# A change to a kernel

A Trainium2 kernel in raw Bass. Each change is traced through the code before it is run; then its result is given, and at the end why.

## The inputs

From the reference program:

~~~python
D_MODEL = 1024
BATCH = 1
SEQ = 256
DEPTH = 2
N_EVEN = (DEPTH + 1) // 2
N_ODD = DEPTH // 2
N_SUB = 3
RMS_EPS = 1e-6
FFN_RES = 0.5
D_FF = ((8 * D_MODEL // 3 + 127) // 128) * 128
POOL_WINDOWS = (2, 4, 8, 16)
POOL_GROUPS = len(POOL_WINDOWS)
POOL_DIM = D_MODEL // 2
POOL_GROUP_DIM = POOL_DIM // POOL_GROUPS
D_SSM = D_MODEL
SSD_HEADDIM = 64
SSD_HEADS = D_SSM // SSD_HEADDIM
SSD_GROUPS = 2
D_STATE = 128
CONV_K = 4
CONV_DIM = D_SSM + 2 * SSD_GROUPS * D_STATE
SSD_CHUNK = 128
IN_AB = POOL_DIM + D_SSM + CONV_DIM + SSD_HEADS
OUT_AB = POOL_DIM + D_SSM
MLA_HEADS = 16
QK_NOPE = 64
QK_ROPE = 32
V_DIM = 64
Q_LORA = 768
KV_LORA = 256
IN_MLA = Q_LORA + KV_LORA + QK_ROPE
ROPE_THETA = 10000.0
Q_BLOCK = 128
DEPTH_2 = 1
MEM_LEN = 256
HEAD_DIM = 64
N_HEADS = D_MODEL // HEAD_DIM
N_KV_GROUPS = 4
HEADS_PER_GROUP = N_HEADS // N_KV_GROUPS
CMP_BLOCK = 32
CMP_STRIDE = 16
SEL_BLOCK = 64
SEL_TOP_N = 16
WINDOW = 512
SEL_Q_CHUNK = 16
CONV_CH = D_MODEL
CONV_WIDTH = 31
def setup_inputs(seed=0):
    out = dict(first_inputs(seed))
    for name, value in second_inputs(seed + 1).items():
        if name != "x":
            out[name + "_2"] = value
    return out
def setup_inputs(seed=0):
    import zlib
    import numpy as np
    out = dict(_drawn_inputs(seed))
    spreads = {}
    factors = {'pool_scale': 6.117,
     'ssd_conv_b': 7.591,
     'ssd_d': 8.0,
     'ssd_norm_g': 4.305,
     'mla_q_norm_g': 8.0,
     'mla_kv_norm_g': 8.0,
     'norm_mix_g_2': 6.385,
     'conv_dw_b_2': 11.392,
     'conv_ln_g_2': 23.351,
     'conv_ln_b_2': 21.917,
     'cmp_pos_2': 3.568,
     'norm_x_g_2': 168.146,
     'norm_ffn_g_2': 11.502,
     'final_norm_g_2': 22.836}
    for name, (base, spread) in spreads.items():
        noise = np.random.default_rng([zlib.crc32(name.encode()), seed]).standard_normal(out[name].shape)
        drawn = base * np.exp(spread * noise) if base else spread * noise
        out[name] = __import__('jax').numpy.asarray(drawn.astype(out[name].dtype))
    for name, factor in factors.items():
        out[name] = (out[name] * factor).astype(out[name].dtype)
    return out
~~~

## The kernel

This version passes the check below. Parts that the changes do not touch are left out, as marked.

~~~python
from contextlib import ExitStack
import math
import numpy as np
import concourse.bass as bass
from concourse import mybir
F32 = mybir.dt.float32
F32R = mybir.dt.float32r
I32 = mybir.dt.int32
ALU = mybir.AluOpType
ACT = mybir.ActivationFunctionType
AX = mybir.AxisListType.X
P = 128
D = 1024
L = 256
QT = L // P
# ... lines 16 to 19 left out
EPS = 1e-6
NEG = -1e30
BLK = 1024
RING = 6
# ... lines 24 to 34 left out
def offsets(table):
    at, out = 0, {}
    for name, width in table:
# ... lines 38 to 46 left out
def build(nc, a):
    n_stream = N_BLOCKS
    ctx = ExitStack()
    with ctx:
# ... lines 51 to 57 left out
            def up(self, by=1):
                self.n += by
                return by
        raw = sb("raw", [P, RING, BLK])
        w_hi = sb("w_hi", [P, RING, BLK], F32R)
        w_lo = sb("w_lo", [P, RING, BLK], F32R)
        x = sb("resid", [P, QT, D])
        t_hi = sb("t_hi", [P, 12, L], F32R)
        t_lo = sb("t_lo", [P, 12, L], F32R)
        tmp = sb("tmp", [P, 2, 512])
        act_s = sb("act_s", [P, 2, 512])
        g_hi = sb("g_hi", [P, 2, L], F32R)
        g_lo = sb("g_lo", [P, 2, L], F32R)
# ... lines 71 to 75 left out
        grow = sb("grow", [P, D])
        cact = sb("cact", [P, KT])
        biasc = sb("biasc", [P, QT, 16, HEADS])
        st = sb("st", [P, 64])
# ... lines 80 to 82 left out
        AW = 16464
        arena = sb("arena", [P, AW])
        ps = [ctx.enter_context(nc.psum_tensor(f"ps{i}", [P, 512], F32)) for i in range(8)]
# ... lines 86 to 103 left out
        ident = cs("ident")
        V, A, T, G = Count("vector_steps"), Count("scalar_steps"), Count("tensor_steps"), Count("pool_steps")
        landed = [sem(f"block_landed{i}") for i in range(RING)]
        pair_bias = [sem(f"pair_bias_landed{i}") for i in range(3)]
        hi_done, lo_done, used = sem("block_hi_done"), sem("block_lo_done"), sem("block_used")
# ... lines 109 to 112 left out
        diag_made, row_summed, row_kept = sem("gate_diagonal_made"), sem("gate_row_summed"), sem("gate_row_kept")
# ... lines 114 to 117 left out
        block = ctx.enter_context(nc.Block())
        E, VE, TE, GE = nc.scalar, nc.vector, nc.tensor, nc.gpsimd
        blocks = {"pe": 0, "hi": 0, "lo": 0}
# ... lines 121 to 138 left out
            def _(act):
                split_hi(act, h)
            @block.vector
            def _(dve):
                split_lo(dve, h)
# ... lines 144 to 269 left out
        def normalize(src, dst, src_ready, landed_first=None):
            pooled = {}
            halves = (slice(0, 512), slice(512, 1024))
            for q in range(QT):
                @block.scalar
                def _(act):
# ... lines 276 to 278 left out
                    for f, fs in enumerate(halves):
                        act.wait_ge(V.sem, src_ready[q, f])
                        E.activation(dst(q)[:, fs], src(q)[:, fs], ACT.Square, scale=1.0 / 32,
                                       accum_out=st[:, 2 * q + f:2 * q + f + 1]).then_inc(A.sem, A.up())
                @block.gpsimd
                def _(pool):
                    pool.wait_ge(A.sem, A.n)
                    GE.tensor_scalar(st[:, 8 + q:9 + q], st[:, 2 * q:2 * q + 1], st[:, 2 * q + 1:2 * q + 2], EPS,
                                       ALU.add, ALU.add).then_inc(G.sem, G.up())
                    pool.wait_ge(G.sem, G.n)
                    GE.tensor_tensor(st[:, 16 + q:17 + q], st[:, 8 + q:9 + q], st[:, 60:61], ALU.pow).then_inc(G.sem, G.up())
                pooled[q] = G.n
            @block.vector
            def _(dve):
                for q in range(QT):
                    dve.wait_ge(G.sem, pooled[q])
                    for f, fs in enumerate(halves):
                        VE.tensor_scalar(dst(q)[:, fs], src(q)[:, fs], st[:, 16 + q:17 + q], None, ALU.mult).then_inc(V.sem, V.up())
                        src_ready[q, f] = V.n
        XN = AW - 2048
        first_norm = {(q, f): V.n for q in range(QT) for f in range(2)}
        for c in range(PRE):
            @block.vector
            def _(dve):
                if c == 0:
                    dve.wait_ge(first_in.sem, first_in.n)
                    dve.wait_ge(A.sem, A.n)
                mod_products(dve, c, range(KT), first=c == 0)
            @block.tensor
            def _(pe):
                if c == 0:
                    pe.wait_ge(first_in.sem, first_in.n)
                mod_turn(pe, c, first=c == 0)
            @block.vector
            def _(dve):
                mod_add(dve, c)
            if c == 0:
                @block.scalar
                def _(act):
                    for half in range(2):
                        mod_load(act, half, 3)
                bias_tables()
            if c == 1:
                normalize(lambda q: x[:, q, :], lambda q: ar(XN, QT, D)[:, q, :], first_norm, landed_first=inputs)
                for _i in range(2):
                    next_split()
        @block.scalar
# ... lines 326 to 339 stand in the diff
                @block.scalar
                def _(act):
                    act.wait_ge(V.sem, V.n)
                    act.wait_ge(A.sem, A.n)
                    for q in range(QT):
                        for s, (b, e) in enumerate(segs):
                            E.activation(dst(q)[:, b:e], src(q)[:, b:e], ACT.Square,
                                           accum_out=st[:, q * n + s:q * n + s + 1]).then_inc(A.sem, A.up())
                @block.vector
                def _(dve):
                    dve.wait_ge(A.sem, A.n)
                    for q in range(QT):
                        for s, (b, e) in enumerate(segs):
                            i = q * n + s
                            VE.tensor_scalar(st[:, 8 + i:9 + i], st[:, i:i + 1], 1.0 / (e - b), EPS,
                                               ALU.mult, ALU.add).then_inc(V.sem, V.up())
                @block.gpsimd
                def _(pool):
                    pool.wait_ge(V.sem, V.n)
                    GE.tensor_tensor(st[:, 16:16 + 2 * n], st[:, 8:8 + 2 * n],
                                       st[:, 60:61].to_broadcast([P, 2 * n]), ALU.pow).then_inc(G.sem, G.up())
                @block.vector
                def _(dve):
                    dve.wait_ge(G.sem, G.n)
                    for q in range(QT):
                        for s, (b, e) in enumerate(segs):
                            i = q * n + s
                            VE.tensor_scalar(dst(q)[:, b:e], src(q)[:, b:e], st[:, 16 + i:17 + i], None, ALU.mult).then_inc(V.sem, V.up())
                        for f in range(2):
                            src_ready[q, f] = V.n
                src = dst
            def pair_slot(kt):
                return (tmp if kt < 4 else act_s)[:, (kt // 2) % 2, :]
# ... lines 373 to 379 stand in the diff
                else:
                    place = 4 + kt if kt < 4 else 6 + kt % 2
                lo = L if by_tokens and kt >= 6 else 0
                return ps[place][:, lo:lo + L]
            def transpose_tile(kt, qs):
                @block.tensor
                def _(pe):
                    if kt == 0 and qs[0] == 0:
                        pe.wait_ge(A.sem, entry[1])
                    if mods_before and kt == (5 if by_tokens else 3) and qs[0] == 0:
                        pe.wait_ge(mod_added, mods_before)
                    prior = kt - 2
                    if kt >= (6 if by_tokens else 4) and qs[-1] == QT - 1:
                        if prior % 2 == 0:
                            pe.wait_ge(V.sem, emptied[prior])
                        else:
# ... lines 396 to 402 stand in the diff
            def empty_tile(kt):
                bank, slot = in_bank(kt), pair_slot(kt)[:, (kt % 2) * L:(kt % 2 + 1) * L]
                if kt % 2 == 0:
                    @block.vector
                    def _(dve):
                        dve.wait_ge(T.sem, turned_at[kt])
                        dve.wait_ge(A.sem, entry[1])
                        if done and kt == 0:
                            dve.wait_ge(V.sem, entry[0])
                        if scale is None:
                            VE.tensor_copy(slot, bank).then_inc(V.sem, V.up())
                        elif shift is None:
                            VE.tensor_scalar(slot, bank, scale(kt), None, ALU.mult).then_inc(V.sem, V.up())
                        else:
                            VE.tensor_scalar(slot, bank, scale(kt), shift(kt), ALU.mult, ALU.add).then_inc(V.sem, V.up())
                    emptied[kt] = V.n
                else:
                    @block.scalar
                    def _(act):
                        act.wait_ge(T.sem, turned_at[kt])
                        act.wait_ge(V.sem, entry[0])
                        if scale is None:
                            E.activation(slot, bank, ACT.Copy).then_inc(A.sem, A.up())
                        elif shift is None:
                            E.activation(slot, bank, ACT.Copy, scale=scale(kt)).then_inc(A.sem, A.up())
                        else:
                            E.activation(slot, bank, ACT.Identity, scale=scale(kt), bias=shift(kt)).then_inc(A.sem, A.up())
# ... lines 430 to 434 left out
                def _(act):
                    act.wait_ge(V.sem, emptied[kt])
                    act.wait_ge(A.sem, emptied[kt + 1])
                    E.activation(hi2, src2, ACT.Copy).then_inc(A.sem, A.up())
# ... lines 439 to 444 left out
                def _(dve):
                    dve.wait_ge(A.sem, hi_step[kt])
                    VE.tensor_tensor(lo2, src2, hi2.bitcast(F32), ALU.subtract).then_inc(V.sem, V.up())
# ... lines 448 to 462 left out
        def split_T(src, kt, n):
            @block.scalar
            def _(act):
                act.wait_ge(V.sem, V.n)
                act.wait_ge(T.sem, T.n)
                act.wait_ge(used, blocks["pe"])
                E.activation(t_hi[:, kt:kt + n, :].rearrange("p a b -> p (a b)"), src, ACT.Copy).then_inc(A.sem, A.up())
            @block.vector
            def _(dve):
                dve.wait_ge(A.sem, A.n)
                VE.tensor_tensor(t_lo[:, kt:kt + n, :].rearrange("p a b -> p (a b)"), src,
                                   t_hi[:, kt:kt + n, :].rearrange("p a b -> p (a b)").bitcast(F32), ALU.subtract).then_inc(V.sem, V.up())
            for k in range(kt, kt + n):
                kt_ready[k] = (V.n, A.n)
        rows_made = [0]
        gate_diag = ar(AW - 1024, KT, P)
        def gate_start(kind):
            rows_made[0] += 1
            @block.vector
            def _(dve):
# ... lines 483 to 485 left out
                dve.wait_ge(mod_added, min(N_MOD, kind[0] // 4 + 2))
                if rows_made[0] > 1:
                    dve.wait_ge(row_kept, rows_made[0] - 1)
# ... lines 489 to 491 left out
        def gate_products(pe):
            pe.wait_ge(diag_made, rows_made[0])
            for k in range(2):
                last = TE.matmul(ps[6 + k][:, :], cs("ones"),
                                 gate_diag[:, 4 * k:4 * k + 4, :].rearrange("p a b -> p (a b)"), start=True, stop=True)
            last.then_inc(row_summed, 1)
        def gate_keep(act, kind):
            act.wait_ge(row_summed, rows_made[0])
            E.activation(grow[:, 0:512], ps[6][:, :], ACT.Copy, scale=float(kind[1]))
            E.activation(grow[:, 512:1024], ps[7][:, :], ACT.Copy, scale=float(kind[1])).then_inc(row_kept, 1)
        def triple(out, xh, xl, wh, wl, w_first, start, stop):
            for i, (xx, ww) in enumerate(((xh, wh), (xl, wh), (xh, wl))):
                lhs, rhs = (ww, xx) if w_first else (xx, ww)
                last = TE.matmul(out, lhs, rhs, start=start and i == 0, stop=stop and i == 2)
            return last
        def rows_product(n_kt, width, kt0=0, kind=None, put_off=False, chained=False, tile_of=None):
            tile = tile_of or (lambda k: kt0 + k)
            per = BLK // width
            hv = (width + 511) // 512
            wd = min(width, 512)
            n_blk = -(-n_kt // per)
            fresh = turned["at"] == (V.n, A.n)
# ... lines 514 to 519 stand in the diff
                def _(pe):
# ... lines 521 to 549 stand in the diff
                    for _ in group:
                        next_split()
                if kind is not None and group[0] == 1:
                    gate_start(kind)
                if kind is not None and group[0] == 3:
                    @block.tensor
                    def _(pe):
                        gate_products(pe)
# ... lines 558 to 564 stand in the diff
            blocks["pe"] += 1
            s = h % RING
            fresh = turned["at"] == (V.n, A.n)
            turned["at"] = (V.n, A.n + 1) if fresh else (0, 0)
            @block.tensor
            def _(pe):
                if not fresh:
                    pe.wait_ge(V.sem, V.n)
                    pe.wait_ge(A.sem, A.n)
                pe.wait_ge(lo_done, h + 1)
                for k in range(KT):
                    if fresh:
                        pe.wait_ge(V.sem, kt_ready[k][0])
                        pe.wait_ge(A.sem, kt_ready[k][1])
                    ws = slice(k * n, (k + 1) * n)
                    last = triple(bank[0:n, 0:L], t_hi[:, k, :], t_lo[:, k, :], w_hi[:, s, ws], w_lo[:, s, ws], True,
# ... lines 581 to 584 left out
            def _(act):
                act.wait_ge(T.sem, T.n)
                act.wait_ge(used, blocks["pe"])
                act.wait_ge(V.sem, V.n)
                E.activation(tmp[0:n, 0, 0:L], bank[0:n, 0:L], ACT.Copy).then_inc(A.sem, A.up())
            acc_free[0] = acc_free[1] = (V.n, A.n)
        def keep_rows(keep):
            for q in range(QT):
# ... lines 593 to 599 stand in the diff
                    keep(q)
                acc_free[q] = (acc_free[q][0], A.n)
            pay_splits()
        def narrow_turn(n, bank):
            @block.tensor
            def _(pe):
                pe.wait_ge(A.sem, A.n)
                for q in range(QT):
                    last = TE.transpose(bank[:, q * n:(q + 1) * n], tmp[0:n, 0, q * P:(q + 1) * P], ident[0:n, 0:n])
                last.then_inc(T.sem, T.up())
        def columns_product(n_tiles, evac, chained=False):
            fresh = turned["at"] == (V.n, A.n)
            for pair in range(n_tiles // 2):
                bank = ps[4 + pair % 2]
                for half in range(2):
# ... lines 615 to 618 left out
                    def _(pe):
                        if half == 0:
                            if pair >= 2 or chained:
# ... lines 622 to 626 left out
                        pe.wait_ge(lo_done, h + 1)
                        wv_hi = w_hi[:, s, :].rearrange("p (k c) -> p k c", c=P)
                        wv_lo = w_lo[:, s, :].rearrange("p (k c) -> p k c", c=P)
                        for k in range(KT):
                            if pair == 0 and half == 0 and fresh:
                                pe.wait_ge(V.sem, kt_ready[k][0])
                                pe.wait_ge(A.sem, kt_ready[k][1])
# ... lines 634 to 651 left out
        def ffn(call, n_mod, mod0, residual, next_mod=None):
            h0 = blocks["pe"]
# ... lines 654 to 656 left out
            fresh = turned["at"] == (V.n, A.n)
            def slot(j):
                return (h0 + j) % RING
            def pe_body(pe, i, first, last_body, mod):
                for t in range(2):
                    for which in range(2):
                        j = 2 * t + which
                        pe.wait_ge(lo_done, h0 + j + 1 + RING * i)
                        if which == 0 and not (first and call == 0):
                            pe.wait_ge(gated, hb + 2 * i + (t - 1))
                        wh = w_hi[:, slot(j), :].rearrange("p (k c) -> p k c", c=P)
                        wl = w_lo[:, slot(j), :].rearrange("p (k c) -> p k c", c=P)
                        for k in range(KT):
                            if first and j == 0 and fresh:
                                pe.wait_ge(V.sem, kt_ready[k][0])
                                pe.wait_ge(A.sem, kt_ready[k][1])
                            last = triple(ps[4 + t][:, which * L:(which + 1) * L], t_hi[:, k, :], t_lo[:, k, :],
                                          wh[:, k, :], wl[:, k, :], True, k == 0, k == KT - 1)
                        last.then_inc(used, 1)
                        if last_body and t == 0 and which == 0 and residual is not None:
                            gate_products(pe)
# ... lines 678 to 697 stand in the diff
                                mod_turn(pe, mod)
                    return
                for t in range(2):
                    j = 4 + t
                    pe.wait_ge(lo_done, h0 + j + 1 + RING * i)
                    pe.wait_ge(gate_lo, hb + t + 1 + 2 * i)
                    for q in range(QT):
                        qs = slice(q * P, (q + 1) * P)
                        for f in range(2):
                            fs = slice(f * 512, (f + 1) * 512)
                            last = triple(ps[2 * q + f][:, :], g_hi[:, t, qs], g_lo[:, t, qs],
                                          w_hi[:, slot(j), fs], w_lo[:, slot(j), fs], False,
                                          first and t == 0, last_body and t == 1)
                    last.then_inc(used, 1)
                    if t == 0 and mod is not None:
                        mod_turn(pe, mod)
            def hi_next(act, i, j, static):
                h = h0 + j + RING
# ... lines 716 to 723 left out
                E.activation(w_hi[:, s, :], raw[:, s, :], ACT.Copy).then_inc(hi_done, 1)
            def lo_next(dve, i, j, static):
# ... lines 726 to 733 left out
                VE.tensor_tensor(w_lo[:, s, :], raw[:, s, :], w_hi[:, s, :].bitcast(F32),
                                 ALU.subtract).then_inc(lo_done, 1)
            def act_body(act, i, static, mod, more):
                for t in range(2):
# ... lines 738 to 740 left out
                    act.wait_ge(used, h0 + 2 * t + 2 + RING * i)
# ... lines 742 to 802 left out
            if n_mod:
                blocks["hi"] = h0 + RING
                emit(0, 1, with_mod)
                if n_mod == FG:
                    emit(1, FG - 1, with_mod)
                    if residual is not None:
                        gate_start(residual)
                    emit(FG - 1, FG, with_mod)
                else:
                    emit(1, n_mod - 1, with_mod)
                    emit(n_mod - 1, n_mod, with_mod)
                    for i in range(n_mod, FG):
                        if i == FG - 1 and residual is not None:
                            gate_start(residual)
                        emit(i, i + 1, no_mod)
            else:
                emit(0, 1, no_mod)
                emit(1, FG - 1, no_mod)
                if residual is not None:
                    gate_start(residual)
                emit(FG - 1, FG, no_mod)
            blocks["pe"] = h0 + FG * RING
            blocks["hi"] = min(n_stream, h0 + FG * RING + RING - 2)
            owed[0] = 2
            if next_mod is not None:
                mod_first(next_mod, place_free=True)
            add_residual(residual)
# ... lines 830 to 853 stand in the diff
                        x_ready[q, f] = V.n
        def norm_x(gain, mods=None, ready=None, mods_before=0):
            if mods is not None:
                sh, sc = mods
                @block.vector
                def _(dve):
# ... lines 860 to 863 left out
                    VE.scalar_tensor_tensor(out=sg[:, :], in0=modc[:, sc:sc + 8], scalar=1.0, in1=gain(0, 8),
                                              op0=ALU.add, op1=ALU.mult).then_inc(V.sem, V.up())
                turn(lambda q: x[:, q, :], KT, [(0, D)], lambda k: sg[:, k:k + 1], lambda k: modc[:, sh + k:sh + k + 1],
                     dst=lambda q: ar(XN, QT, D)[:, q, :], ready=ready or dict(x_ready), done=ready is not None,
                     mods_before=mods_before)
            else:
                turn(lambda q: x[:, q, :], KT, [(0, D)], lambda k: gain(k, 1), None,
                     dst=lambda q: ar(XN, QT, D)[:, q, :], ready=dict(x_ready))
# ... lines 872 to 874 left out
        norm_x(lambda k, n: col("norm_g", k, n), (mod_at(0, 0), mod_at(0, 1)), ready=first_norm, mods_before=PRE)
# ... lines 876 to 879 left out
        up = ar(6180, 4, 272)
# ... lines 881 to 893 left out
        def _(pool):
            pool.wait_ge(T.sem, T.n)
            pool.wait_ge(used, blocks["pe"])
            GE.memset(xb[:, :, 0:3], 0.0).then_inc(G.sem, G.up())
            GE.memset(up[:, :, 0:16], 0.0).then_inc(G.sem, G.up())
# ... lines 899 to 912 left out
            def _(act):
                act.wait_ge(V.sem, V.n)
                E.activation(dte, dtu, ACT.Exp).then_inc(A.sem, A.up())
                E.activation(alog, rowv[:, 16:32], ACT.Exp).then_inc(A.sem, A.up())
            @block.vector
            def _(dve):
                dve.wait_ge(A.sem, A.n)
                VE.tensor_scalar(dtu, dte, 1.0, None, ALU.add).then_inc(V.sem, V.up())
            @block.scalar
            def _(act):
                act.wait_ge(V.sem, V.n)
                E.activation(dtv, dtu, ACT.Ln).then_inc(A.sem, A.up())
# ... lines 925 to 939 left out
        def evac_xbc(pair, bank):
            dst = xb[:, 2 * pair:2 * pair + 2, 3:259] if pair < 6 else up[:, 2 * pair - 12:2 * pair - 10, 16:272]
            @block.scalar
            def _(act):
                act.wait_ge(T.sem, T.n)
                act.wait_ge(used, blocks["pe"])
                act.wait_ge(V.sem, V.n)
                E.activation(dst, bank[:, :].rearrange("p (a b) -> p a b", b=L), ACT.Copy).then_inc(A.sem, A.up())
# ... lines 948 to 965 left out
            def _(act):
                act.wait_ge(V.sem, V.n)
                E.activation(xc[:, 2 * pair:2 * pair + 2, :], xc[:, 2 * pair:2 * pair + 2, :], ACT.Silu).then_inc(A.sem, A.up())
# ... lines 969 to 1000 left out
        def _(act):
            act.dma_start(u_dram, u_keep[:, :].unsqueeze(1)
                          .to_broadcast([HEADS, P, 384])).then_inc(scratch.sem, scratch.up(16))
        meanwhile.append(window_step)
        rows_product(KT, D, chained=True, put_off=True)
# ... lines 1006 to 1054 left out
                def _(act):
                    act.wait_ge(V.sem, V.n)
                    E.activation(dend, dend, ACT.Exp).then_inc(A.sem, A.up())
                    E.activation(eacs, acs, ACT.Exp).then_inc(A.sem, A.up())
            if n % 2 == 0 and n < 4:
                @block.vector
                def _(dve):
                    dve.wait_ge(T.sem, T.n)
                    dve.wait_ge(used, blocks["pe"])
                    VE.tensor_copy(xs[:, q, t0 * P:(t0 + 4) * P], bank[:, :]).then_inc(V.sem, V.up())
# ... lines 1065 to 1128 left out
            def _(act):
                act.wait_ge(V.sem, less_at[n])
                E.activation(decay[:, n % 2, :], decay[:, n % 2, :], ACT.Exp).then_inc(A.sem, A.up())
# ... lines 1132 to 1141 left out
                def _(pe):
                    for g_ in range(2):
                        last = TE.matmul(ps[4 + g_][:, :], xc[:, 10 + g_, P:2 * P], state[:, g_ * 512:(g_ + 1) * 512],
                                         start=True, stop=True)
                    last.then_inc(T.sem, T.up())
# ... lines 1147 to 1199 left out
        turn(lambda q: ys[:, q, :], KT, [(0, 512), (512, 1024)], lambda k: col("ssd_norm", k), None,
             dst=lambda q: xs[:, q, :])
# ... lines 1202 to 1207 left out
                def _(dve):
                    mod_products(dve, PRE + FG, range(2 * between[0] - 8, 2 * between[0] - 6))
            if between[0] == 9:
                @block.tensor
                def _(pe):
                    pe.wait_ge(row_kept, rows_made[0])
                    mod_turn(pe, PRE + FG)
                @block.vector
                def _(dve):
                    mod_add(dve, PRE + FG)
        meanwhile.append(left_over)
        rows_product(12, D, kind=(mod_at(0, 5), 1.0), put_off=True)
# ... lines 1220 to 1226 left out
        def attention(n, spans, dk, scores, values, dv, out, scale, bias, prepare=None, v0=0):
            at = [0]
            for kts in spans:
                at.append(at[-1] + P * len(kts))
            width = at[-1]
# ... lines 1232 to 1234 left out
            for step in range(n + 3):
# ... lines 1236 to 1239 left out
                if 0 <= h < n:
# ... lines 1241 to 1255 left out
                    def _(dve):
# ... lines 1257 to 1264 left out
                        else:
                            for q, (lo, hi, b) in enumerate(bias(h)):
                                VE.tensor_tensor_reduce(out=sl[:, lo:hi], in0=bank[:, lo:hi], in1=b, scale=-scale,
                                                        scalar=3e38, op0=ALU.add, op1=ALU.min,
                                                        accum_out=nm[:, q:q + 1]).then_inc(V.sem, V.up())
                                sc_free[h] = V.n
                    @block.scalar
                    def _(act):
                        act.wait_ge(V.sem, V.n)
                        for q in range(QT):
                            E.activation(sl[:, at[q]:at[q + 1]], sl[:, at[q]:at[q + 1]], ACT.Exp,
                                         scale=1.0 if bias is None else -1.0,
# ... lines 1277 to 1291 left out
                    def _(act):
                        act.wait_ge(T.sem, s_used[h])
                        E.activation(tmp[:, h % 2, 0:width], pbank[:, 0:width], ACT.Copy).then_inc(A.sem, A.up())
                        pt_evac[h] = A.n
# ... lines 1296 to 1330 left out
        def _(dve):
# ... lines 1332 to 1334 left out
            TWO_PI = 2 * math.pi
            parts, rest = [], TWO_PI
# ... lines 1337 to 1361 left out
        def _(act):
            act.wait_ge(V.sem, V.n)
            E.activation(sinr, ang, ACT.Sin).then_inc(A.sem, A.up())
            E.activation(cosr, rnd, ACT.Sin).then_inc(A.sem, A.up())
# ... lines 1366 to 1378 left out
        rows_product(KT, D, put_off=True)
# ... lines 1380 to 1399 left out
        rows_product(6, D, put_off=True)
# ... lines 1401 to 1404 left out
        rows_product(6, 512, chained=True, put_off=True)
# ... lines 1406 to 1409 left out
        def _(dve):
            dve.wait_ge(A.sem, A.n)
            for q in range(QT):
                q3 = qm[:, q, :].rearrange("p (h d) -> p h d", d=96)
                rope(dve, None, q3[:, :, 64:96], q, HEADS, q3[:, :, 64:80], q3[:, :, 80:96])
        for part in range(2):
            rows_product(2, D, kt0=6, chained=True, put_off=True)
            def keep_kv(q):
                for f in range(2):
                    src = ps[2 * q + f][:, :].rearrange("p (h d) -> p h d", d=P)
                    h0 = 8 * part + 4 * f
# ... lines 1421 to 1455 left out
        rows_product(KT, D, kind=(mod_at(1, 5), 1.0), put_off=True)
# ... lines 1457 to 1459 left out
        def norm_rows(gain):
            @block.gpsimd
            def _(pool):
                pool.wait_ge(V.sem, V.n)
                pool.dma_start(grow[:, :], a[gain][0:1, :].to_broadcast([P, D])).then_inc(later.sem, later.up(16))
            for q in range(QT):
                @block.scalar
                def _(act):
# ... lines 1468 to 1470 left out
                    for f in range(2):
                        fs = slice(f * 512, (f + 1) * 512)
                        act.wait_ge(V.sem, x_ready[q, f])
                        E.activation(ar(XN, QT, D)[:, q, fs], x[:, q, fs], ACT.Square, scale=1.0 / 32,
                                       accum_out=st[:, 2 * q + f:2 * q + f + 1]).then_inc(A.sem, A.up())
# ... lines 1476 to 1483 left out
                def _(dve):
                    dve.wait_ge(G.sem, G.n)
                    dve.wait_ge(later.sem, later.n)
                    for f in range(2):
                        fs = slice(f * 512, (f + 1) * 512)
# ... lines 1489 to 1530 left out
            def _(act):
                act.wait_ge(T.sem, T.n)
                act.wait_ge(used, blocks["pe"])
                act.wait_ge(V.sem, cin_step.get(pair - 2, cin_at))
                E.activation(s, bank[:, L:2 * L], ACT.Sigmoid).then_inc(A.sem, A.up())
            @block.vector
            def _(dve):
                dve.wait_ge(A.sem, A.n)
                VE.tensor_tensor(cin[:, pair, 30:286], bank[:, 0:L], s, ALU.mult).then_inc(V.sem, V.up())
# ... lines 1540 to 1543 left out
                def _(act):
                    act.wait_ge(T.sem, T.n)
                    act.wait_ge(used, blocks["pe"])
                    E.activation(gates[:, :, :].rearrange("p a b -> p (a b)"), ps[7][:, 0:96], ACT.Sigmoid).then_inc(A.sem, A.up())
# ... lines 1548 to 1566 left out
        def _(pool):
            pool.wait_ge(V.sem, V.n)
            pool.wait_ge(A.sem, A.n)
            GE.memset(act_s[:, :, :], 0.0).then_inc(G.sem, G.up())
# ... lines 1571 to 1593 left out
        def evac_q(dst, scale=1.0):
            def evac(pair, bank):
                @block.scalar
                def _(act):
                    act.wait_ge(T.sem, T.n)
                    act.wait_ge(used, blocks["pe"])
                    E.activation(dst[:, 2 * pair:2 * pair + 2, :].rearrange("p a b -> p (a b)"), bank[:, :],
                                   ACT.Copy, scale=scale).then_inc(A.sem, A.up())
            return evac
        columns_product(4, evac_cmp_in, chained=True)
        columns_product(2, evac_keys(0), chained=True)
        columns_product(2, evac_keys(1), chained=True)
        columns_product(8, evac_q(qT, scale64), chained=True)
# ... lines 1607 to 1610 left out
        for kind in range(2):
# ... lines 1612 to 1626 left out
            def _(act):
                act.wait_ge(T.sem, cmp_mm[kind])
                E.activation(zk[0:64, 60:61], cmp_pos[kind][0:64, 0:1], ACT.Copy).then_inc(A.sem, A.up())
                act.wait_ge(A.sem, A.n)
                E.activation(zk[0:64, 0:60], cmp_z[kind][0:64, 0:60], ACT.Silu, bias=zk[0:64, 60:61]).then_inc(A.sem, A.up())
# ... lines 1632 to 1706 left out
                    def _(act):
                        act.wait_ge(used, h + 1)
                        E.activation(dst[:, 2 * (pair % 4):2 * (pair % 4) + 2, :].rearrange("p a b -> p (a b)"),
                                       ps[pair % 2][:, :], ACT.Copy).then_inc(A.sem, A.up())
# ... lines 1711 to 1714 left out
                def _(act):
                    split_hi(act, ahead)
# ... lines 1717 to 1722 left out
                def _(dve):
                    split_lo(dve, ahead)
# ... lines 1725 to 1759 left out
        def _(act):
            act.wait_ge(V.sem, V.n)
            E.activation(pn, pn, ACT.Exp).then_inc(A.sem, A.up())
# ... lines 1763 to 1791 left out
        def _(act):
            act.wait_ge(T.sem, T.n)
            for q in range(QT):
                E.activation(pc_t[:, :, q * P:(q + 1) * P], ps[6 + q][:, :].rearrange("p (g t) -> p g t", t=P),
                               ACT.Copy).then_inc(A.sem, A.up())
# ... lines 1797 to 1835 left out
            def _(act):
                act.wait_ge(V.sem, sc_read[n])
                for q, (lo, hi) in enumerate(in_q):
                    E.activation(act_s[:, n % 2, lo:hi], act_s[:, n % 2, lo:hi], ACT.Exp, scale=-1.0,
                                   bias=nm[:, q:q + 1], accum_out=sums[:, q:q + 1]).then_inc(A.sem, A.up())
# ... lines 1841 to 1873 left out
            def _(act):
                act.wait_ge(T.sem, turned_n[n])
                E.activation(tmp[:, n % 2, 0:3 * P], ps[4 + n % 2][:, 0:3 * P], ACT.Copy).then_inc(A.sem, A.up())
# ... lines 1877 to 1895 left out
            def _(act):
                act.wait_ge(T.sem, pv_done[4 * pr + 3])
                E.activation(qT[:, pr, :], ps[6 + pr % 2][:, 0:L], ACT.Copy).then_inc(A.sem, A.up())
# ... lines 1899 to 1931 left out
        def _(act):
            act.wait_ge(V.sem, V.n)
            for v in (gconv, gattn):
                E.activation(v, v, ACT.Sigmoid).then_inc(A.sem, A.up())
        @block.vector
        def _(dve):
            dve.wait_ge(T.sem, T.n)
            VE.tensor_scalar(mean, ps[2][:, 0:L], 1.0 / D, None, ALU.mult).then_inc(V.sem, V.up())
            dve.wait_ge(V.sem, V.n)
            VE.tensor_tensor(cv, cv, mean.unsqueeze(1).to_broadcast([P, KT, L]), ALU.subtract).then_inc(V.sem, V.up())
        @block.scalar
        def _(act):
            act.wait_ge(V.sem, V.n)
            E.activation(square, cv, ACT.Square).then_inc(A.sem, A.up())
        channel_sums(square, ps[3])
        @block.vector
        def _(dve):
            dve.wait_ge(A.sem, A.n)
            VE.tensor_tensor(gattn, gattn, qT, ALU.mult).then_inc(V.sem, V.up())
            dve.wait_ge(T.sem, T.n)
            VE.tensor_scalar(rstd, ps[3][:, 0:L], 1.0 / D, EPS, ALU.mult, ALU.add).then_inc(V.sem, V.up())
        @block.scalar
        def _(act):
            act.wait_ge(V.sem, V.n)
            E.activation(rstd, rstd, ACT.Sqrt).then_inc(A.sem, A.up())
# ... lines 1957 to 1978 left out
            def _(dve):
                dve.wait_ge(A.sem, conv_hi[pr])
                VE.tensor_tensor(t_lo[:, two, :], cv[:, two, :], t_hi[:, two, :].bitcast(F32), ALU.subtract).then_inc(V.sem, V.up())
# ... lines 1982 to 2021 left out
                def _(dve):
                    dve.wait_ge(A.sem, y_hi[pr])
                    VE.tensor_tensor(t_lo[:, to, :], gattn[:, two, :], t_hi[:, to, :].bitcast(F32), ALU.subtract).then_inc(V.sem, V.up())
# ... lines 2025 to 2046 left out
        rows_product(KT, D, put_off=True, tile_of=out_tile)
# ... lines 2048 to 2054 left out
        def _(pe):
            pe.wait_ge(later.sem, later.n)
# ... lines 2057 to 2060 left out
        rows_product(KT, D, put_off=True)
# ... lines 2062 to 2074 left out
        rows_product(KT, D, put_off=True)
# ... lines 2076 to 2080 left out
        def _(sp):
            sp.wait_ge(V.sem, V.n)
            sp.dma_start(a["out"].rearrange("(q p) d -> p q d", p=P), x[:, :, :]).then_inc(stored.sem, stored.up(16))
            sp.wait_ge(stored.sem, stored.n)
# ... lines 2085 to 2094 left out
    per = BLK // n
# ... lines 2096 to 2107 left out
    parts = [
        ffn_blocks(i["ffn_w13"][0, 0], i["ffn_w2"][0, 0]),
        in_one_block(ab[:, 3072:3088]), by_columns(ab[:, 1536:3072]), by_columns(ab[:, 0:512]), by_rows(ab[:, 512:1536]), by_rows(np.roll(i["ab_w_out"][0], -512, axis=0)),
        ffn_blocks(i["ffn_w13"][0, 1], i["ffn_w2"][0, 1]),
        ffn_blocks(i["ffn_w13"][1, 0], i["ffn_w2"][1, 0]),
        in_one_block(mi[:, 1024:1056]), by_rows(mi[:, 0:1024]), by_rows(uq[:, 0:1024]), by_rows(uq[:, 1024:1536]),
# ... lines 2114 to 2184 left out
    mod = i["mod_w"].reshape(2, 2, 4, P, 18, MODC).transpose(0, 4, 1, 3, 2, 5).reshape(N_MOD, 2, P, 4 * MODC)
# ... lines 2186 to 2200 left out
~~~

## The check

Each version is built for the chip and then run in the instruction-level simulator with its race detector on. The run must end, and the outputs must be finite and agree with the reference within bounds. A version can fail by a data race, a semaphore race, a deadlock, NaN or inf, wrong values, a read of memory that it has not written, or a refusal by the build. The simulator fills memory that was never written with NaN and refuses most reads of bytes that still belong to an earlier tile.

## Change 1, to the kernel above

~~~diff
--- before.py
+++ after.py
@@ -326,14 +326,44 @@
         def _(act):
             for half in range(2):
                 mod_load(act, half, PRE, extra=8 * PRE)
+        rstd_diag = ar(AW - 256, QT, P)
+        junk = ar(AW - 1280, 2, 512)
+        def squares(src, ready):
+            for q in range(QT):
+                pooled = {}
+                for f in range(2):
+                    fs = slice(f * 512, (f + 1) * 512)
+                    @block.scalar
+                    def _(act):
+                        act.wait_ge(V.sem, ready[q, f])
+                        if (q, f) == (0, 0):
+                            act.wait_ge(A.sem, A.n)
+                        E.activation(junk[:, f, :], src(q)[:, fs], ACT.Square, scale=1.0 / 32,
+                                       accum_out=st[:, 2 * q + f:2 * q + f + 1]).then_inc(A.sem, A.up())
+                    pooled[f] = A.n
+                @block.gpsimd
+                def _(pool):
+                    pool.wait_ge(A.sem, pooled[0])
+                    GE.tensor_scalar(st[:, 8 + q:9 + q], st[:, 2 * q:2 * q + 1], EPS, None, ALU.add).then_inc(G.sem, G.up())
+                    pool.wait_ge(A.sem, pooled[1])
+                    pool.wait_ge(G.sem, G.n)
+                    GE.tensor_scalar(st[:, 16 + q:17 + q], st[:, 8 + q:9 + q], st[:, 2 * q + 1:2 * q + 2], -0.5,
+                                       ALU.add, ALU.pow).then_inc(G.sem, G.up())
+                at = G.n
+                @block.vector
+                def _(dve):
+                    dve.wait_ge(G.sem, at)
+                    VE.tensor_scalar(rstd_diag[:, q, :], ident, st[:, 16 + q:17 + q], None, ALU.mult).then_inc(V.sem, V.up())
+                ready[q, 0] = ready[q, 1] = V.n
         x_ready = {}
         kt_ready = {}
         turned = {"at": (0, 0)}
         def turn(src, n_kt, segs=None, scale=None, shift=None, kt0=0, dst=None, ready=None, done=False, mods_before=0):
             src_ready = ready or {(q, f): V.n for q in range(QT) for f in range(2)}
-            if segs and segs[0] == (0, D):
-                if not done:
-                    normalize(src, dst, src_ready)
+            by_tokens = bool(segs) and segs[0] == (0, D) and not done
+            if by_tokens:
+                squares(src, src_ready)
+            elif segs and segs[0] == (0, D):
                 src = dst
             elif segs:
                 n = len(segs)
@@ -373,7 +403,6 @@
             entry = (V.n, A.n)
             emptied = {}
             hi_step, turned_at = {}, {}
-            by_tokens = bool(segs) and segs[0] == (0, D) and not done
             def in_bank(kt):
                 if by_tokens:
                     place = (4, 5, 0, 1, 6, 7, 6, 7)[kt]
@@ -396,7 +425,11 @@
                             pe.wait_ge(A.sem, emptied[prior])
                     for q in qs:
                         pe.wait_ge(V.sem, src_ready[q, kt // 4])
-                        last = TE.transpose(in_bank(kt)[:, q * P:(q + 1) * P], src(q)[:, kt * P:(kt + 1) * P], ident)
+                        if by_tokens:
+                            last = TE.matmul(in_bank(kt)[:, q * P:(q + 1) * P], src(q)[:, kt * P:(kt + 1) * P],
+                                             rstd_diag[:, q, :], start=True, stop=True)
+                        else:
+                            last = TE.transpose(in_bank(kt)[:, q * P:(q + 1) * P], src(q)[:, kt * P:(kt + 1) * P], ident)
                     if qs[-1] == QT - 1:
                         last.then_inc(T.sem, T.up())
                 turned_at[kt] = T.n
@@ -514,6 +547,7 @@
             tail = min(2, n_blk)
             groups = [[i] for i in range(n_blk - tail)] + [list(range(n_blk - tail, n_blk))]
             h0 = blocks["pe"]
+            hv_of[0] = hv
             for group in groups:
                 blocks["pe"] += len(group)
                 @block.tensor
@@ -521,29 +555,32 @@
                     if group[0] == 0 and not fresh and not chained:
                         pe.wait_ge(V.sem, V.n)
                         pe.wait_ge(A.sem, A.n)
+                    last_group = group[-1] == n_blk - 1
+                    parts = [(f,) for f in range(hv)] if last_group else [tuple(range(hv))]
                     for q in range(QT):
                         qs = slice(q * P, (q + 1) * P)
                         if group[0] == 0 and chained:
                             pe.wait_ge(V.sem, acc_free[q][0])
                             pe.wait_ge(A.sem, acc_free[q][1])
-                        for i in group:
-                            s = (h0 + i) % RING
-                            if q == 0:
-                                pe.wait_ge(lo_done, h0 + i + 1)
-                            for j in range(min(per, n_kt - i * per)):
-                                k = i * per + j
-                                if q == 0 and (fresh or chained):
-                                    pe.wait_ge(V.sem, kt_ready[tile(k)][0])
-                                    pe.wait_ge(A.sem, kt_ready[tile(k)][1])
-                                for f in range(hv):
-                                    ws = slice(j * width + f * 512, j * width + f * 512 + wd)
-                                    last = triple(ps[q * 2 + f][:, 0:wd], t_hi[:, tile(k), qs], t_lo[:, tile(k), qs],
-                                                  w_hi[:, s, ws], w_lo[:, s, ws], False, k == 0, k == n_kt - 1)
-                            if q == QT - 1:
-                                last.then_inc(used, 1)
-                        if q == 0 and group[-1] == n_blk - 1:
-                            last.then_inc(T.sem, T.up())
-                            acc_step[0] = T.n
+                        for part in parts:
+                            for i in group:
+                                s = (h0 + i) % RING
+                                if q == 0 and part[0] == 0:
+                                    pe.wait_ge(lo_done, h0 + i + 1)
+                                for j in range(min(per, n_kt - i * per)):
+                                    k = i * per + j
+                                    if q == 0 and part[0] == 0 and (fresh or chained):
+                                        pe.wait_ge(V.sem, kt_ready[tile(k)][0])
+                                        pe.wait_ge(A.sem, kt_ready[tile(k)][1])
+                                    for f in part:
+                                        ws = slice(j * width + f * 512, j * width + f * 512 + wd)
+                                        last = triple(ps[q * 2 + f][:, 0:wd], t_hi[:, tile(k), qs], t_lo[:, tile(k), qs],
+                                                      w_hi[:, s, ws], w_lo[:, s, ws], False, k == 0, k == n_kt - 1)
+                                if q == QT - 1 and part[-1] == hv - 1:
+                                    last.then_inc(used, 1)
+                            if last_group and (q, part[-1]) != (QT - 1, hv - 1):
+                                last.then_inc(T.sem, T.up())
+                                acc_step[q, part[-1]] = T.n
                 if put_off and len(group) > 1:
                     owed[0] = len(group)
                 else:
@@ -558,7 +595,7 @@
                     @block.scalar
                     def _(act):
                         gate_keep(act, kind)
-        acc_free = {}
+        acc_free, hv_of = {}, [0]
         bank_free = {}
         def narrow_product(n, bank):
             h = blocks["pe"]
@@ -593,7 +630,7 @@
                 @block.scalar
                 def _(act):
                     if q == 0:
-                        act.wait_ge(T.sem, acc_step[0])
+                        act.wait_ge(T.sem, acc_step[0, hv_of[0] - 1])
                     else:
                         act.wait_ge(T.sem, T.n)
                         act.wait_ge(used, blocks["pe"])
@@ -678,20 +715,20 @@
                 if last_body:
                     for q in range(QT):
                         qs = slice(q * P, (q + 1) * P)
-                        for t in range(2):
+                        for f, t in ((0, 0), (1, 0), (0, 1), (1, 1)) if q == 0 else ((0, 0), (0, 1), (1, 0), (1, 1)):
                             j = 4 + t
-                            if q == 0:
+                            if q == 0 and f == 0:
                                 pe.wait_ge(lo_done, h0 + j + 1 + RING * i)
                                 pe.wait_ge(gate_lo, hb + t + 1 + 2 * i)
-                            for f in range(2):
-                                fs = slice(f * 512, (f + 1) * 512)
-                                last = triple(ps[2 * q + f][:, :], g_hi[:, t, qs], g_lo[:, t, qs],
-                                              w_hi[:, slot(j), fs], w_lo[:, slot(j), fs], False, False, t == 1)
-                            if q == 1:
+                            fs = slice(f * 512, (f + 1) * 512)
+                            last = triple(ps[2 * q + f][:, :], g_hi[:, t, qs], g_lo[:, t, qs],
+                                          w_hi[:, slot(j), fs], w_lo[:, slot(j), fs], False, False, t == 1)
+                            if q == 1 and f == 1:
                                 last.then_inc(used, 1)
+                            elif t == 1:
+                                last.then_inc(T.sem, T.up())
+                                acc_step[q, f] = T.n
                         if q == 0:
-                            last.then_inc(T.sem, T.up())
-                            acc_step[0] = T.n
                             if mod is not None:
                                 if residual is not None:
                                     pe.wait_ge(row_kept, rows_made[0])
@@ -830,24 +867,23 @@
         acc_step = {}
         def add_residual(kind):
             for q in range(QT):
-                @block.vector
-                def _(dve):
-                    if q == 0:
-                        dve.wait_ge(T.sem, acc_step[0])
-                        dve.wait_ge(A.sem, A.n)
-                    else:
-                        dve.wait_ge(T.sem, T.n)
-                        dve.wait_ge(used, blocks["pe"])
-                    product = (tmp if q == 0 else act_s)
-                    if kind is not None:
-                        dve.wait_ge(row_kept, rows_made[0])
-                        for f in range(2):
-                            VE.tensor_tensor(product[:, f, :], ps[2 * q + f][:, :], grow[:, f * 512:(f + 1) * 512],
-                                               ALU.mult).then_inc(V.sem, V.up())
-                    for f in range(2):
+                for f in range(2):
+                    @block.vector
+                    def _(dve):
+                        if (q, f) == (QT - 1, 1):
+                            dve.wait_ge(used, blocks["pe"])
+                        else:
+                            dve.wait_ge(T.sem, acc_step[q, f])
+                        if (q, f) == (0, 0):
+                            dve.wait_ge(A.sem, A.n)
+                        product = (tmp if q == 0 else act_s)
                         fs = slice(f * 512, (f + 1) * 512)
                         if kind is not None:
-                            dve.wait_ge(V.sem, V.n - 1)
+                            if (q, f) == (0, 0):
+                                dve.wait_ge(row_kept, rows_made[0])
+                            VE.tensor_tensor(product[:, f, :], ps[2 * q + f][:, :], grow[:, fs],
+                                               ALU.mult).then_inc(V.sem, V.up())
+                            dve.wait_ge(V.sem, V.n)
                             VE.tensor_tensor(x[:, q, fs], x[:, q, fs], product[:, f, :], ALU.add).then_inc(V.sem, V.up())
                         else:
                             VE.tensor_tensor(x[:, q, fs], x[:, q, fs], ps[2 * q + f][:, :], ALU.add).then_inc(V.sem, V.up())
~~~

### Trace

1. Hunks in order.
- Hunk 1 adds `rstd_diag` (arena AW-256..AW), `junk` (AW-1280..AW-256) and `squares`, which uses `st` columns 0-3, 8-9 and 16-17 with A, G and V. In `turn`, the not-done token case keeps `src` as `x` instead of normalizing into XN.
- Hunk 2 removes the later `by_tokens` line.
- Hunk 3 turns the transposes of that case into matmuls against `rstd_diag`.
- Hunks 4-6 set `hv_of`, reorder the last group of `rows_product` by column half, and key `acc_step` by (q, f).
- Hunk 7 changes the wait in `keep_rows`.
- Hunk 8 reorders the last body of `ffn`.
- Hunk 9 makes `add_residual` run per (q, f).

2. Arithmetic of hunk 1. Square with scale 1/32 sums x²/1024 over each half. Pool forms s0+EPS, then `(… + st[:, 2q+1])` to the power -0.5, which is the rstd of the full row. DVE writes ident times rstd, a diagonal. The matmul gives out[i,j] = sum over k of x[k,i]·diag[k,j] = x[j,i]·rstd[j], the normalized transpose. The values agree with the removed path.

3. Operand legality. The matmul reads two F32 SBUF operands, K=128, N=128, and writes fp32 to PSUM, as `cs("ones")` with `gate_diag` already does. Pool touches only SBUF. A pointer first scalar with an immediate second stands in `normalize` already, and `ALU.pow` already runs on Pool there. Nothing illegal is printed.

4. RAW chain in `squares`. For q=0: ACT f=0 increments A, ACT f=1 increments A. Pool waits `pooled[0]`, writes st 8, waits `pooled[1]` and `G.sem, G.n`, then reads st 8 and st 1. DVE waits `at`, then writes `rstd_diag[:, 0, :]`. `ready[0, *]` becomes that V count. PE waits `src_ready[q, kt // 4]` before each matmul with the same q, so no unwritten diagonal is read. q=1 uses st 2, 3, 9, 17, with no overlap.

5. Does ACT need `ready[1, f]` intact after the q=0 assignment? Only keys (0, 0) and (0, 1) are replaced, so q=1 still waits for the add to its own x half. `ready` is a `dict(x_ready)` copy, so `x_ready` itself keeps its counts.

6. `junk` is indexed by f only: q=1 f=0 overwrites the `junk[:, 0, :]` that q=0 f=0 wrote, with no A wait between. Is that write-write pair ordered? Both are ACT instructions. The PSUM page of the Trainium skill calls the ScalarE queue strict FIFO, and `gate_keep` signals only its second ACT write while consumers use both. Nothing reads `junk`, so the values cannot matter. Whether the detector wants a semaphore for a same-engine write pair is not shown; this remains the residual risk.

7. Arena overlap: `junk` and `rstd_diag` lie over `gate_diag` (AW-1024..AW). PE reads `gate_diag` in `gate_products`. `add_residual` at (0, 0) waits `row_kept`, and ACT then waits for a V count after it, so the old reads are finished. In the other direction, a later `gate_start` writes over `rstd_diag`. By then DVE has waited `turned_at[kt]` for even tiles and `hi_step`, whose ACT step follows `emptied[kt + 1]`, so all the transposing matmuls are complete. `junk` writes precede via `dve.wait_ge(A.sem, entry[1])`. With kind None, (0, 0) still waits `acc_step[0, 0]`, past every earlier PE read.

8. `x` is now read by PE directly. The next writer is `add_residual`, which waits on a T count from later PE work in order, and (0, 0) waits A for the ACT reads. No open hazard there.

9. PSUM banks of the token case are (4,5,0,1,6,7,6,7). Bank 0 was read by the residual add; the V count in `src_ready` follows all four adds, because the diagonals come later on DVE. `start=True` on columns 128:256 clears bits of the bank, not data, so the q=0 columns stand. The emptied-waits for kt 6 and 7 are unchanged; the loop that orders the tiles (lines 448-462) is left out.

10. `rows_product`, width 1024, n_kt 8: per=1, hv=2, groups [0]..[5], [6,7]. In group [6,7], q=0: part (0,) does blocks 6, 7 into ps[0], T+1, `acc_step[0,0]`; part (1,) does ps[1], T+1. q=1: ps[2], T+1; then ps[3] with `used` at block 6 and block 7. That totals 8 uses and 3 T steps. No instruction gets both T and `used`: T is skipped exactly at (1, 1). Start k==0 and stop k==7 fall once per bank.

11. Width 512, hv=1: parts [(0,)]. q=0 gives `acc_step[0, 0]`; q=1 increments only `used`. `keep_rows` waits `acc_step[0, hv_of[0] - 1]` = [0, 0], and for hv=2 [0, 1], the later half. Both exist. The lo and kt waits run at q=0, part[0]==0, before any later part. When the only group holds block 0, part (1,) again has `start` at k=0 on its own bank.

12. `ffn` last body, q=0: pairs (f,t) are 00, 10, 01, 11; the `gate_lo` and `lo_done` waits come at f=0 for t=0 and then t=1, before each first use. T falls at 01 and 11. q=1: 00, 01 (T), 10 (`used`, slot 4), 11 (`used`, slot 5). Slot 4 is fully read by 10, so release is safe and in order. Start is False everywhere, with earlier bodies having started the banks.

13. `add_residual`: (0,0), (0,1), (1,0) wait their T counts; DVE reads ps[0] while PE writes ps[1], another bank. (1,1) waits `used` at `blocks["pe"]`, whose last increment is the ps[3] matmul itself. The removed T.n wait at q=1 is therefore covered. `row_kept` at (0, 0) serves the later halves on the in-order DVE. `dve.wait_ge(V.sem, V.n)` follows the product write. Overwrites of `tmp` and `act_s` come after the A wait. `x_ready[q, f]` sits inside the per-half body and is set for all four keys.

14. Deadlock check: could `row_kept` wait on DVE work behind it? `gate_start` is issued earlier on DVE, and `gate_products` precedes the last group on PE. `entry[1]` on PE needs squares, which after `add_residual` need V adds whose T and `used` steps are earlier on PE, and at (0, 0) also ACT's own earlier steps. No cycle is visible. The names `hv_of` and `acc_step` are bound before the first calls; a leftover `acc_step[0]` in hidden lines cannot be judged.

15. Weighing: no certain fault was found. The riskiest new access is PE reading `rstd_diag` in the shared arena tail, closed by `pe.wait_ge(V.sem, src_ready[q, kt // 4])`. The unsynchronised ACT rewrite of `junk` is the one possible objection, a data race if counted. The forecast is a pass.

Verdict before the run: it passes the check (chance of passing: 77 in 100).

### Result

The version was refused by the build.

~~~text
AssertionError: tensor_scalar on nc.gpsimd: op0=add and op1=pow must each be one of bypass, add, subtract, mult, max, min, is_equal, is_gt, is_ge, is_le, is_lt, the Pool engine's TENSOR_SCALAR op set (neuron-cc: NCC_IXCG966 "Instruction engine check failed (Pool)"; a bit-vector op pair is a Vector-engine-only form there, NCC_IBIR766). not_equal and the bit-vector ops run on nc.vector.tensor_scalar; divide, pow, mod and abs_max on neither engine's tensor_scalar
  line 902, in norm_x: turn(lambda q: x[:, q, :], KT, [(0, D)], lambda k: sg[:, k:k + 1], lambda k: modc[:, sh + k:sh + k + 1],
  line 365, in turn: squares(src, src_ready)
  line 344, in squares: @block.gpsimd
  line 350, in _: GE.tensor_scalar(st[:, 16 + q:17 + q], st[:, 8 + q:9 + q], st[:, 2 * q + 1:2 * q + 2], -0.5,
~~~

## Trying a fix

The message refuses `tensor_scalar` on `nc.gpsimd` with `op0=add` and `op1=pow`: `pow` is outside the Pool op set it lists, and on neither engine's `tensor_scalar`. Its line 350 is the second Pool instruction of `squares`, added by hunk 1, which joins the second half sum and the power -0.5 in `ALU.add, ALU.pow`. Line 902 only reaches it through `turn`. Step 3 took the operation as already in use, but `normalize` and the segmented branch raise to the power with `GE.tensor_tensor` against `st[:, 60:61]`. A repair can split add from power, with a G wait between, since the power reads the new sum. Moving the power to `VE.tensor_scalar` is barred too. No other printed `tensor_scalar` uses `pow`.

~~~diff
--- before.py
+++ after.py
@@ -348,6 +348,8 @@
                     pool.wait_ge(A.sem, pooled[1])
                     pool.wait_ge(G.sem, G.n)
-                    GE.tensor_scalar(st[:, 16 + q:17 + q], st[:, 8 + q:9 + q], st[:, 2 * q + 1:2 * q + 2], -0.5,
-                                       ALU.add, ALU.pow).then_inc(G.sem, G.up())
+                    GE.tensor_scalar(st[:, 8 + q:9 + q], st[:, 8 + q:9 + q], st[:, 2 * q + 1:2 * q + 2], None,
+                                       ALU.add).then_inc(G.sem, G.up())
+                    pool.wait_ge(G.sem, G.n)
+                    GE.tensor_tensor(st[:, 16 + q:17 + q], st[:, 8 + q:9 + q], st[:, 60:61], ALU.pow).then_inc(G.sem, G.up())
                 at = G.n
                 @block.vector
~~~

The add keeps the operation that line 347 already passed, and the power takes the form `normalize` builds with, so the refusal should go. Each q now adds three G steps; `at = G.n` still names the last. The in-place sum is ordered by G waits on both sides. The refusal stopped the build, so later faults may show: the unwaited second ACT write of `junk`, or a left-out reader of `acc_step[0]`. These are the main risks. Chance of passing: 69 in 100.

The patched version failed with a data race.

~~~text
RaceCondition: Single-core race (core 0)
WRITE(arena) without proper synchronization with prior op WRITE(arena) which is Activation instruction #160, but this WRITE is only synchronized with Activation instructions through #159.
Prior Instruction I-1509 : ACT Activation wait:S[scalar_steps]>=13 out=[dt.float32@arena_set+15184:[[16464, 128], [1, 512]], dt.float32@st_set:[[64, 128], [1, 1]]] in=[dt.float32@resid_set:[[2048, 128], [1, 512]], 0, 0.03125, 0] func=ActivationFunctionType.Square  update:S[scalar_steps]++1
Current Instruction I-1530 : ACT Activation wait:S[vector_steps]>=22 out=[dt.float32@arena_set+15184:[[16464, 128], [1, 512]], dt.float32@st_set+2:[[64, 128], [1, 1]]] in=[dt.float32@resid_set+1024:[[2048, 128], [1, 512]], 0, 0.03125, 0] func=ActivationFunctionType.Square  update:S[scalar_steps]++1
~~~

### A second try, on top of the first

The first cause was right: the build now accepts the power, and a fault that the refusal hid shows, the one step 6 left as residual risk. Both instructions are ACT `Square` writes at arena offset 15184, which is AW-1280 = 16464-1280, so `junk[:, 0, :]`. I-1509 writes it with `accum_out` in `st` column 0 (q=0, f=0); I-1530 writes it again with column 2 (q=1, f=0), after a wait on `vector_steps` alone. That count comes from `ready[1, 0]` and does not cover I-1509's own step, so queue order is not accepted as completion. The line at fault is `if (q, f) == (0, 0):`, which limits the A wait to the first write. `junk[:, 1, :]` has the same slip at q=1. A wait on `A.n` at each f=0 covers both halves.

~~~diff
--- before.py
+++ after.py
@@ -337,5 +337,5 @@
                     def _(act):
                         act.wait_ge(V.sem, ready[q, f])
-                        if (q, f) == (0, 0):
+                        if f == 0:
                             act.wait_ge(A.sem, A.n)
                         E.activation(junk[:, f, :], src(q)[:, fs], ACT.Square, scale=1.0 / 32,
~~~

At q=1, f=0, `A.n` counts both q=0 squares, so ACT waits for its own two earlier writes, and the f=1 write that follows is covered by the same wait. The awaited increments lie earlier on ACT, so no cycle arises, and no count changes. What remains is a later race or another fault in the run; the reordered `rows_product`, `ffn` and `add_residual` have not been shown clean past this point. Chance of passing: 77 in 100.

The patched version passed the check.

The run confirms that the check accepts the split power and the moved wait together; the patched version was not run on a chip. The first edit cures the refusal. The second removes the reported race with more order than needed: q=1, f=0 now also waits for q=0, f=1, which writes the other `junk` slot. No printed line reads `junk`, so no result depends on this order; the wait gives the check the order that it asks for. The change's hunks stay, with no other place left to mend for the check.

## Why change 1 failed

The rule of the refusal comes from the build's own message: an ALU op is allowed per instruction form and engine. Before the change the lines were protected because the scalar form did only the sum, and the power took its exponent as a tensor operand.

The second rule comes from the race detector. Two ACT writes of the same bytes must be ordered through the completion of the earlier one, by a wait on its own count or on a count that follows it, or by an explicit drain; queue order alone does not do, even where nothing reads the bytes. TensorE differs: the matmuls of `triple` write the same PSUM bytes with no wait between them, and the check accepts that. Before the change each square was written to its own part of `dst(q)`, so no two squares of one call met.

On a chip. The build refuses this version, so no program exists and nothing reaches a chip.

The trace in hindsight. Step 3 went wrong. It closed legality with "`ALU.pow` already runs on Pool there", having checked the operand shape of one instruction and the op of another. Setting the new line beside the printed Pool lines would have shown that the scalar form with that op had no precedent.

Step 6 saw the repeated write and the missing A wait, and left open whether the detector objects. It does. The V count in `ready[1, 0]` comes from an add that is issued before the squares and waits for none of them, so it does not order the second write after the first.

Step 15 weighed the risks wrongly. It ranked the read of `rstd_diag` first and called the rewrite of `junk` the one possible objection, while the power that step 3 let through was refused before any race could show.

Step 7 judged the overlap of `rstd_diag` and `junk` with `gate_diag` to be ordered. The patched version keeps that placement and passed.

Step 10's recount holds: three T steps in the last group and eight `used` increments over all blocks.

To carry over. When a change moves an ALU op into another instruction form or to another engine, check the op against what that form accepts on that engine. An op seen in `GE.tensor_tensor` is no evidence for `GE.tensor_scalar`. When scratch in SBUF is reused, find the wait, direct or through another engine's count, or the explicit drain that orders the second write after the first, also between two ACT instructions and even if nothing reads the scratch.
